# A change to a kernel

A Trainium2 kernel in raw Bass. Each change is traced through the code before it is run; then its result is given, and at the end why.

## The inputs

From the reference program:

~~~python
D_MODEL = 1024
BATCH = 1
SEQ = 512
DEPTH = 1
DEC_BATCH = 8
DEC_SEQ = 1
PAST_LEN = 256
PAGE_SIZE = 128
HEAD_DIM = 64
H_FOX = 8
H_NSA = 8
H_KV = 2
GQA_GROUP = H_NSA // H_KV
W_FOX = H_FOX * HEAD_DIM
W_NSA = H_NSA * HEAD_DIM
W_KV = H_KV * HEAD_DIM
D_FF = 2816
CMP_STRIDE = 16
CMP_LEN = 32
CMP_RATIO = CMP_LEN // CMP_STRIDE
CMP_HIDDEN = HEAD_DIM
SLC_LEN = 64
SLC_TOPN = 16
WINDOW = 512
ROPE_THETA = 10000.0
Q_BLOCK = 128
EPS = 1e-6
NEG = -1e30
FORCE_SCORE = 1e4
N_PAGES = PAST_LEN // PAGE_SIZE
N_POOL = (5 * DEC_BATCH * N_PAGES + 3) // 4
WIN_BUF = min(WINDOW, PAST_LEN)
IN_SPLITS = (W_FOX, W_FOX, W_FOX, H_FOX, W_NSA, 6 * W_KV, 3 * H_NSA)
IN_COLS = W_FOX * 3 + H_FOX + W_NSA + 6 * W_KV + 3 * H_NSA
kernel_name = 'hymba_fox_nsa_macaron_decode_step'
~~~

The reference program's inputs, by name, type and shape:

~~~text
x_prompt: float32 [1, 512, 1024]
x_sample: float32 [8, 1, 1024]
cache_fox_kv: float32 [1, 20, 128, 2, 8, 64]
cache_fox_logf: float32 [1, 20, 128, 8]
cache_nsa_kv: float32 [1, 20, 128, 4, 2, 64]
state_nsa_win_kv: float32 [1, 8, 256, 2, 2, 64]
page_table: int32 [8, 2]
g_ffn1_pre: float32 [1, 1024]
w_ffn1_gate: float32 [1, 1024, 2816]
w_ffn1_up: float32 [1, 1024, 2816]
w_ffn1_down: float32 [1, 2816, 1024]
g_ffn1_post: float32 [1, 1024]
g_mix_pre: float32 [1, 1024]
w_in: float32 [1, 1024, 2848]
b_fox_f: float32 [1, 8]
w_cmpk_1: float32 [1, 2048, 64]
w_cmpk_2: float32 [1, 64, 64]
pe_cmpk: float32 [1, 32, 64]
w_cmpv_1: float32 [1, 2048, 64]
w_cmpv_2: float32 [1, 64, 64]
pe_cmpv: float32 [1, 32, 64]
g_fox_out: float32 [1, 512]
g_nsa_out: float32 [1, 512]
w_out: float32 [1, 1024, 1024]
g_mix_post: float32 [1, 1024]
g_ffn2_pre: float32 [1, 1024]
w_ffn2_gate: float32 [1, 1024, 2816]
w_ffn2_up: float32 [1, 1024, 2816]
w_ffn2_down: float32 [1, 2816, 1024]
g_ffn2_post: float32 [1, 1024]
~~~

## The kernel

This version passes the check below. Parts that the changes do not touch are left out, as marked.

~~~python
from contextlib import ExitStack
import numpy as np
import concourse.bass as bass
from concourse import mybir
F32 = mybir.dt.float32
F32R = mybir.dt.float32r
BF16 = mybir.dt.bfloat16
I32 = mybir.dt.int32
ALU = mybir.AluOpType
ACT = mybir.ActivationFunctionType
AX = mybir.AxisListType
P = 128
D_MODEL, SEQ, DEC, PAST, PAGE = 1024, 512, 8, 256, 128
TOK = SEQ + DEC
HALF = TOK // 2
DH, HF, HN, HKV = 64, 8, 8, 2
D_FF = 2816
CMP_STRIDE, CMP_LEN = 16, 32
THETA, EPS, NEG = 10000.0, 1e-6, -1e30
KT = D_MODEL // P
# ... lines 21 to 24 left out
NPG = PAST // PAGE
NPAGE = DEC * NPG
N_POOL = (5 * NPAGE + 3) // 4
NEWK = PAST + 1
N_CMP = (SEQ - CMP_LEN) // CMP_STRIDE + 1
N_CMP_S = (PAST - CMP_LEN) // CMP_STRIDE + 1
XLEN = SEQ + DEC * PAST + CMP_LEN
# ... lines 32 to 37 stand in the diff
NPROJ = len(TILES)
ROPED = ("nq", "cmpk", "slck", "wink")
AUXED = ROPED + ("fg", "fv", "slcv", "winv")
STACKED = ("fq", "nq", "fk", "slck", "wink")
STORED = {5 + n: ("fox", n) for n in range(8)}
STORED.update({17: ("nsa", 0), 20: ("nsa", 1), 18: ("nsa", 2), 21: ("nsa", 3), 19: ("win", 0), 22: ("win", 1)})
# ... lines 44 to 46 left out
GAINS = ["ffn1_pre", "ffn1_post", "mix_pre", "out", "mix_post", "ffn2_pre", "ffn2_post"]
FFN_ITEMS = 2 * FT + 2 * 2 * KT
IT_PROJ = FFN_ITEMS
IT_OUT = IT_PROJ + NPROJ
IT_F2 = IT_OUT + KT
N_ITEMS = IT_F2 + FFN_ITEMS
FFN_STEPS = FFN_ITEMS // 2
def const_columns():
    at, out = 0, {}
# ... lines 56 to 67 left out
def transfers():
    out, k = [], 0
    for f in (1, 2):
        part = []
# ... lines 72 to 82 left out
def unit(v):
    if v < 4 * HF:
        return True, v // 4, 0, v % 4, v // 4
    w = v - 4 * HF
    return False, w // 8, (w // 4) % 2, w % 4, HF + w // 4
# ... lines 88 to 91 left out
        self.kind, self.g, self.size, before, gates = phase
# ... lines 93 to 107 left out
def layer_kernel(nc, I, O):
    with ExitStack() as ctx:
        made = {}
        def sem(name):
            if name not in made:
                made[name] = ctx.enter_context(nc.semaphore(name))
            return made[name]
# ... lines 115 to 126 left out
        class Region:
            def __init__(self, start, size):
                self.at, self.end = start, start + size
            def put(self, name, shape, dt):
                here = self.at
                size = int(np.prod(shape[1:])) * (2 if dt == BF16 else 4)
                self.at += -(-size // 32) * 32
                assert self.at <= self.end, (name, self.at, self.end)
                return nc.alloc_sbuf_tensor_at(name, shape, dt, offset=here)
        cc, ncol = const_columns()
        kept = cc["causal"][0]
        tile_b = TOK * 4
# ... lines 139 to 146 left out
        row_max = fixed.put("row_max", [P, 96], F32)
# ... lines 148 to 150 left out
        fk_new = fixed.put("fk_new", [P, 4, DEC], F32)
        nk_new = fixed.put("nk_new", [P, 2, DEC], F32)
        fq_new = fixed.put("fq_new", [P, 4, DEC], F32)
        nq_new = fixed.put("nq_new", [P, 4, DEC], F32)
        fg_new = fixed.put("fg_new", [P, DEC], F32)
        pages = fixed.put("pages", [1, NPAGE], I32)
        dense = Region(fixed.end, 3 * KT * tile_b + 8 * 4096)
        H = dense.put("H", [P, KT, TOK], F32)
        xh0 = dense.at
# ... lines 160 to 165 stand in the diff
        a0, asize = dense.end, base + room - dense.end
        ffn = Region(a0, asize)
# ... lines 168 to 176 left out
        att = Region(a0, asize)
        OT = att.put("OT", [P, 8, TOK], F32)
# ... lines 179 to 181 left out
        KST = att.put("KST", [P, 8, SEQ], F32R)
        v0 = att.at
        VT = att.put("VT", [P, QT, 512], F32)
        p0 = att.at
        PTS = att.put("PTS", [P, 2, QT, SEQ], F32)
        t0 = att.at
        TR = att.put("TR", [P, 4, TOK], F32)
        r0 = att.at
# ... lines 190 to 195 stand in the diff
        RS = rope.put("RS", [P, TOK], F32)
        fgr = Region(p0, 16384)
        LF = [fgr.put(f"LF{i}", [P, TOK], F32) for i in range(5)]
        cum_hi = fgr.put("cum_hi", [P, SEQ], BF16)
# ... lines 200 to 207 stand in the diff
        PC = cs.put("PC", [P, QT, HN, 32], F32)
        PCT = cs.put("PCT", [P, 2, SEQ], F32)
        cv = Region(v0, 8192)
        kc_new = cv.put("kc_new", [P, P], F32)
# ... lines 212 to 229 stand in the diff
        KW = dk.put("KW", [P, DEC, NEWK], F32)
        PZ[1] = dk.put("PZS", [P, NPG, DEC * ROWS], F32)
        OS = dk.put("OS", [ROWS, 2, DH], F32)
        dp = Region(p0, 16384)
        KD = dp.put("KD", [P, DEC, KCMP], F32)
        PZ[0] = dp.put("PZF", [P, NPG, DEC * ROWS], F32)
        LFS = dp.put("LFS", [ROWS, NEWK], F32)
# ... lines 237 to 258 left out
        ps = ctx.enter_context(nc.psum_tensor("ps", [P, 8, 512], F32))
# ... lines 260 to 275 left out
        def view(ap, start, dims):
            return bass.AP(ap.tensor, ap.offset + start, [list(ap.ap[0])] + dims)
# ... lines 278 to 292 left out
        w_hi, w_lo = sem("w_hi"), sem("w_lo")
        used = sem("items_used")
# ... lines 295 to 297 left out
        def splitter(eng, part):
            def write(k, par, slot, count, j, width):
                if not isinstance(k, int) or k >= 2:
                    eng.wait_ge(used, k - 1)
                if part == "hi":
                    eng.wait_ge(w_raw[slot], count)
                    nc.scalar.copy(WH[:, par, 0:width], RAW[:, slot, j, 0:width]).then_inc(w_hi, 1)
                else:
                    eng.wait_ge(w_hi, k + 1)
                    nc.vector.tensor_tensor(WL[:, par, 0:width], RAW[:, slot, j, 0:width],
                                            WH[:, par, 0:width], ALU.subtract).then_inc(w_lo, 1)
# ... lines 309 to 320 left out
        def stored_sem(j):
            name, n = STORED[j]
            if name == "nsa" and n < 2:
                return f"nsa{n}_stored"
            return f"r_stored{of_kind(j, ROPED) % 2}" if TILES[j] in ROPED else f"t_stored{j % 4}"
# ... lines 326 to 331 stand in the diff
            if run >= 2:
                eng.wait_ge(sem("att_pv"), run - 1)
# ... lines 334 to 337 left out
        def _(sp):
# ... lines 339 to 342 left out
            def stream(first, count):
                for d in range(first, first + count):
                    name, idx, k, n = dmas[d]
                    if d >= 2:
                        done = dmas[d - 2][2] + dmas[d - 2][3]
                        sp.wait_ge(w_hi, done)
                        sp.wait_ge(w_lo, done)
                    width = I["w_" + name].shape[-1]
                    sp.dma_start(RAW[:, d % 2, 0:n, 0:width], source(name, idx, n)).then_inc(w_raw[d % 2], 16)
            def stream_ffn(f, skip):
                for phase in ffn_phases():
# ... lines 354 to 359 left out
                    with sp.Fori(0, (size - 4) // 2) as i:
                        for j in (0, 1):
                            d = first + 2 + j
                            sp.wait_ge(w_hi, i * 4 + (k - 2 + 2 * j))
                            sp.wait_ge(w_lo, i * 4 + (k - 2 + 2 * j))
# ... lines 365 to 367 left out
            sp.dma_start(gains[:, :], I["gains"]).then_inc(sem("gains_in"), 16)
            sp.dma_start(H[:, 0:2, :], I["x"][:, 0:2, :]).then_inc(sem("x_in0"), 16)
            stream(0, 1)
            for q in range(1, 4):
                sp.dma_start(H[:, 2 * q:2 * q + 2, :], I["x"][:, 2 * q:2 * q + 2, :]).then_inc(
                    sem(f"x_in{q}"), 16)
            sp.dma_start(C[:, :], I["consts"][:, 0:kept]).then_inc(sem("consts_in"), 16)
            stream(1, 1)
            sp.dma_start(pages[:, :], I["pages"]).then_inc(sem("pages_in"), 16)
            sp.dma_start(O["win_old"], I["win_old"]).then_inc(sem("old_stored"), 16)
            stream_ffn(0, True)
            n_in = (NPROJ + 1) // 2
            mid = FFN_STEPS
# ... lines 381 to 436 stand in the diff
            sp.wait_ge(sem("old_stored"), 16)
        @block.scalar
        def _(act):
            split, split_behind = splitter(act, "hi")
# ... lines 441 to 448 left out
            def rstd(s, kind, factor, dst, done):
                act.wait_ge(sem(kind), since(kind, s, 1))
                e = 1 if factor == 4 else 0
                nc.scalar.activation(two(ST[:, 0, :]), halves(2), ACT.Ln, scale=factor / D_MODEL,
                                     bias=const("eps")[:, e:e + 1]).then_inc(sem(kind + "_ln"), 1)
                act.wait_ge(sem(kind + "_ln"), since(kind + "_ln", s, 1))
                nc.scalar.activation(dst, ST[:, 0, :], ACT.Exp, scale=-0.5).then_inc(sem(done), 1)
# ... lines 456 to 514 left out
            def store(j):
                if j in STORED:
                    name, n = STORED[j]
                    src = RO[:, of_kind(j, ROPED) % 2, :] if TILES[j] in ROPED else TR[:, j % 4, :]
                    act.dma_start(O[name][n], src).then_inc(sem(stored_sem(j)), 16)
# ... lines 520 to 538 left out
            def softplus():
                act.wait_ge(sem("lf_abs"), 1)
                nc.scalar.activation(LF[2][32:40, :], LF[1][32:40, :], ACT.Exp, scale=-1.0).then_inc(
                    sem("lf_exp"), 1)
                act.wait_ge(sem("lf_exp"), 1)
                nc.scalar.activation(LF[3][32:40, :], LF[2][32:40, :], ACT.Ln,
                                     bias=ones[32:40, 0:1]).then_inc(sem("lf_ln"), 1)
            def forget_out():
                act.wait_ge(sem("lf_done"), 1)
                act.dma_start(O["logf"], LF[4][32:40, :]).then_inc(sem("lf_stored"), 16)
                act.wait_ge(sem("new_cleared"), 1)
# ... lines 550 to 556 stand in the diff
                        stacks(j)
                        store(j)
# ... lines 559 to 565 left out
            def pair_out(t):
                act.wait_ge(sem("att_pv"), runs_of_pair(t)[-1] + 1)
                nc.scalar.copy(OT[:, t, 0:SEQ], ps[:, 6 + t % 2, :]).then_inc(sem("att_out"), 1)
            def attention(u0, u1, pairs):
                pairs = list(pairs)
                for v in range(u0, u1 + 3):
                    if v < u1:
                        W = P * (unit(v)[3] + 1)
# ... lines 574 to 580 stand in the diff
                    if w >= u0 and w % 2:
                        turn_out(act, nc.scalar.copy, w, "att_odd_out")
# ... lines 583 to 588 left out
            project(NB1, NPROJ)
            for n in (0, 1):
                act.wait_ge(sem(f"r_stored{n}"), max(stored_count(j) for j in STORED
                                                     if stored_sem(j) == f"r_stored{n}"))
            act.wait_ge(sem("nsa0_stored"), 16)
# ... lines 594 to 602 stand in the diff
                nc.scalar.copy(KCS[64 * kv:64 * kv + 64, kv, 0:32],
                               ps[64 * kv:64 * kv + 64, 0, 0:32]).then_inc(sem("kc_hi"), 1)
# ... lines 605 to 607 left out
            for h in range(HN):
                act.wait_ge(sem("cmp_scored"), h + 1)
# ... lines 610 to 612 left out
            nc.scalar.activation(PC[:, :, :, :], SCM[:, :, :, :], ACT.Exp).then_inc(sem("cmp_exp"), 1)
            for g in (0, 1):
                act.wait_ge(sem("cmp_back"), g + 1)
                nc.scalar.copy(PCT[:, g, :], ps[:, 6 + g, :]).then_inc(sem("cmp_pct"), 1)
            for n, (a, b) in enumerate(((0, NEWK), (0, NEWK), (0, NEWK), (NEWK, KCMP))):
# ... lines 618 to 620 left out
                nc.scalar.activation(dst[:, a:b], src, ACT.Exp, bias=dmax[:, n:n + 1],
                                     accum_out=dsum[:, n:n + 1]).then_inc(sem("d_exp"), 1)
            for n in range(3):
                act.wait_ge(sem("d_turned"), n + 1)
                for g in range(NPG):
                    act.wait_ge(sem(f"pz_cleared{n}"), 1)
                    q = nc.scalar.copy(view(PZ[n][:, g, :], 0, [[ROWS + HF, DEC], [1, HF]]),
# ... lines 628 to 633 stand in the diff
                    dst = OACC[:, g, :] if t == 0 else OSQ[:, t - 1, :]
                    if g == 1 and t > 0:
                        act.wait_ge(sem("oacc"), t)
                    nc.scalar.activation(dst, OT[:, 4 * g + t, :], ACT.Square).then_inc(sem("osq"), 1)
            for g in (0, 1):
                act.wait_ge(sem("oss"), g + 1)
                nc.scalar.activation(two(OR[:, g, :]), halves(2 + g), ACT.Ln, scale=1.0 / 512,
                                     bias=const("eps")[:, 0:1]).then_inc(sem("oss_ln"), 1)
                act.wait_ge(sem("oss_ln"), g + 1)
                nc.scalar.activation(OR[:, g, :], OR[:, g, :], ACT.Exp, scale=-0.5).then_inc(sem("orstd"), 1)
            for t in range(8):
                act.wait_ge(sem("onormed"), t + 1)
                nc.scalar.activation(XH[:, t, :], OT[:, t, :], ACT.Copy, scale=gain("out", t)).then_inc(
# ... lines 647 to 654 left out
            for t in range(KT):
                act.wait_ge(sem("mixed"), since("mixed", "c", t + 1))
                act.dma_start(O["y"][:, t, :], H[:, t, :]).then_inc(sem("y_stored"), 16)
        @block.vector
        def _(dve):
            split, split_behind = splitter(dve, "lo")
# ... lines 661 to 691 left out
            def ffn(f, s):
                def body(st):
                    k = st.M * 2 + IT_F[f]
                    if st.kind == "gu":
                        dve.wait_ge(used, k + 1)
# ... lines 697 to 699 left out
                        dve.wait_ge(used, k + 2)
# ... lines 701 to 711 left out
                    dve.wait_ge(used, k + 2)
# ... lines 713 to 727 left out
            def rope_part(j):
# ... lines 729 to 737 left out
                for i in before:
                    dve.wait_ge(sem(stored_sem(i)), stored_count(i))
                nc.vector.tensor_tensor(RO[:, r % 2, :], RC[:, :], RS[:, :], ALU.add).then_inc(sem("roped"), 1)
            def stacks(j):
# ... lines 742 to 749 left out
                for h in range(2):
                    part = slice(64 * h, 64 * h + 64)
# ... lines 752 to 761 left out
            def forget_arguments():
                r = slice(32, 32 + HF)
                bias = gains[r, KT * len(GAINS):KT * len(GAINS) + 1]
# ... lines 765 to 793 left out
            def project(j0, j1):
                for j in range(j0, j1 + 1):
                    if j < j1:
                        dve.wait_ge(used, IT_PROJ + j + 1)
                        if j >= 4:
                            old = j - 4
                            if old in STORED and TILES[old] not in ROPED:
                                dve.wait_ge(sem(stored_sem(old)), stored_count(old))
# ... lines 802 to 804 left out
                                dve.wait_ge(sem("turned_out"), 1)
                        nc.vector.tensor_tensor(two(TR[:, j % 4, :]), halves(j % 2), two(R1[:, :]),
# ... lines 807 to 814 stand in the diff
                        if j == 1:
                            forget_arguments()
# ... lines 817 to 824 left out
            def attention(u0, u1):
                for v in range(u0, u1 + 3):
# ... lines 827 to 833 stand in the diff
                        dve.wait_ge(sem("att_exp"), u + 1)
                        nc.vector.reciprocal(row_inv[:, u:u + 1], row_sum[:, u:u + 1]).then_inc(
                            sem("att_inv"), 1)
# ... lines 837 to 842 stand in the diff
            attention(0, 4 * HF)
# ... lines 844 to 853 stand in the diff
                nc.vector.tensor_tensor(KCS[64 - 64 * kv:128 - 64 * kv, kv, 0:32],
                                        ps[64 * kv:64 * kv + 64, 0, 0:32],
                                        KCS[64 * kv:64 * kv + 64, kv, 0:32], ALU.subtract).then_inc(
# ... lines 857 to 859 left out
            for h in range(HN):
# ... lines 861 to 875 left out
            link(nc.vector.reduce_sum(csum[:, :, :], PC[:, :, :, :], AX.X))
            link(nc.vector.reciprocal(csum[:, :, :], csum[:, :, :]))
            link(nc.vector.tensor_tensor(cinv[:, :, :], view(gates[:, :, :], 0, [[24, QT], [3, HN]]),
                                         csum[:, :, :], ALU.mult))
            link(nc.vector.tensor_tensor(PC[:, :, :, :], PC[:, :, :, :], by_row(cinv), ALU.mult))
            nc.vector.tensor_tensor(PC[:, :, :, :], PC[:, :, :, :], by_tile("cok"), ALU.mult).then_inc(
                sem("cmp_p"), 1)
# ... lines 883 to 907 stand in the diff
            link(nc.vector.reduce_sum(picked[:, :], GB[:, :, :], AX.X))
            link(nc.vector.tensor_copy(LFS[:, PAST:NEWK], picked[:, 3:4]))
            dve.wait_ge(sem("lf_in"), 16 * NPAGE)
            link(nc.vector.tensor_tensor_scan(CUMS[:, :], view(ones[0:ROWS, :], 0, [[0, NEWK]]), LFS[:, :],
                                              0.0, ALU.mult, ALU.add))
            dve.wait_ge(sem("kf_scored"), DEC)
            link(nc.vector.tensor_tensor(SC[0][:, :], ps[0:ROWS, 0, 0:NEWK], CUMS[:, :], ALU.subtract))
            nc.vector.reduce_max(dmax[:, 0:1], SC[0][:, :], AX.X, negate=True).then_inc(sem("d_max"), 1)
            for n, bank, a, b in ((1, 2, 0, NEWK), (3, 2, NEWK, KCMP), (2, 3, 0, NEWK)):
                dve.wait_ge(sem("d_scored"), bank - 1)
                nc.vector.reduce_max(dmax[:, n:n + 1], ps[0:ROWS, bank, a:b], AX.X, negate=True).then_inc(
# ... lines 919 to 943 left out
            link(nc.vector.tensor_tensor(EN[:, :, :], view(ps[0:ROWS, 0, :], 0, [[DH, HKV], [1, DH]]),
                                         view(const("is_kv")[0:ROWS, :], 0, [[1, HKV], [0, DH]]), ALU.mult))
            nc.vector.tensor_tensor(OS[:, 1, :], EN[:, 0, :], EN[:, 1, :], ALU.add).then_inc(sem("d_o"), 1)
            for g in (0, 1):
                dve.wait_ge(sem("d_ot"), g + 1)
                for j in (0, 1):
                    q = nc.vector.tensor_copy(
# ... lines 951 to 956 stand in the diff
                    if g + t > 1:
# ... lines 958 to 960 left out
            for t in range(9):
                if t < 8:
                    dve.wait_ge(sem("orstd"), t // 4 + 1)
                    nc.vector.tensor_tensor(OT[:, t, :], OT[:, t, :], OR[:, t // 4, :], ALU.mult).then_inc(
# ... lines 965 to 968 left out
            for t in range(KT):
                dve.wait_ge(used, IT_OUT + t + 1)
# ... lines 971 to 976 left out
        def _(pool):
# ... lines 978 to 1012 left out
            def attention(u0, u1):
                for u in range(u0, u1):
                    fox, h, br, i, _ = unit(u)
                    W = P * (i + 1)
# ... lines 1017 to 1020 left out
                    else:
                        c = 3 * h + 1 + br
                        nc.gpsimd.tensor_scalar(PR[:, u % 4, 0:W], PR[:, u % 4, 0:W], row_inv[:, u:u + 1],
                                                gates[:, i, c:c + 1], ALU.mult, ALU.mult).then_inc(
                            sem("att_scaled"), 1)
            ffn(0, "a")
# ... lines 1027 to 1041 stand in the diff
            for t in range(KT):
                accumulate("b", t, t % 2, t)
# ... lines 1044 to 1047 left out
        def _(pe):
            def ready(k):
                pe.wait_ge(w_hi, k + 1)
                pe.wait_ge(w_lo, k + 1)
            def products(par, n, xh, xl, slot, first=True, last=True, kt0=0, arrived=None):
# ... lines 1053 to 1062 left out
                q.then_inc(used, 1)
# ... lines 1064 to 1134 left out
            def project(j0, j1):
# ... lines 1136 to 1145 left out
                turn(j1 - 1)
            def scores(v):
                fox, h, br, i, _ = unit(v)
# ... lines 1149 to 1157 stand in the diff
                if fox:
                    nc.tensor.matmul(bank[:, 0:W], selb[:, h * P:h * P + P], cumb[:, 0:W],
                                     start=False, stop=False, skip_group_check=True)
                nc.tensor.matmul(bank[:, W - P:W], identb[:, :], causalb[:, :], start=False, stop=True,
                                 skip_group_check=True).then_inc(sem("att_scored"), 1)
            def turn_p(w):
                i = unit(w)[3]
# ... lines 1165 to 1171 left out
            def weigh(run, kb):
                fox, h, br, _, _ = unit(4 * run)
                t, j = (h // 2) + (0 if fox else 4), h % 2
                c = h * DH if fox else br * P + (h // 4) * DH
                if kb == 0:
                    pe.wait_ge(sem("att_even_out"), 2 * run + 2)
                    pe.wait_ge(sem("att_odd_out"), 2 * run + 2)
                    if t >= 2 and j == 0 and br == 0:
                        pe.wait_ge(sem("att_out"), t - 1)
                q = nc.tensor.matmul(ps[64 * j:64 * j + 64, 6 + t % 2, kb * P:SEQ], VT[:, kb, c:c + DH],
                                     PTS[:, run % 2, kb, kb * P:SEQ], start=kb == 0 and br == 0,
# ... lines 1183 to 1188 stand in the diff
                    if v < u1:
                        scores(v)
                    if v - 3 >= u0:
# ... lines 1192 to 1197 stand in the diff
            pe.wait_ge(sem("stack_lo"), of_kind(NB1, STACKED))
            pe.wait_ge(sem("projected"), NB1)
# ... lines 1200 to 1203 left out
            pe.wait_ge(sem("att_out"), 4)
            pe.wait_ge(sem("att_even_out"), 2 * HF)
            project(NB1, NPROJ)
            pe.wait_ge(sem("stack_lo"), of_kind(NPROJ, STACKED))
# ... lines 1208 to 1221 stand in the diff
                             start=True, stop=True).then_inc(sem("cmp_kv"), 1)
            pe.wait_ge(sem("cmp_gelu"), 2)
            nc.tensor.matmul(ps[0:32, 1, 0:P], HID[1][:, 0:32], W2[:, 1, :],
                             start=True, stop=True).then_inc(sem("cmp_kv"), 1)
            nc.tensor.matmul(ps[:, 2, 0:P], HID[1][:, 32:160], W2[:, 1, :],
# ... lines 1227 to 1231 left out
            for h in range(HN):
                if h >= 4:
                    pe.wait_ge(sem("cmp_sct"), h - 3)
                for part in (0, 1):
                    q = nc.tensor.matmul(ps[:, h % 4, :], KCS[:, h // 4, :], QST[:, h, part, :],
                                         start=part == 0, stop=part == 1)
                q.then_inc(sem("cmp_scored"), 1)
            pe.wait_ge(sem("cmp_sct"), HN)
            for i in range(QT):
                for g in (0, 1):
# ... lines 1242 to 1247 stand in the diff
                    q = nc.tensor.transpose(ps[:, 6 + g, i * P:i * P + P],
                                            PC[:, i, 4 * g:4 * g + 4, :].rearrange("p h n -> p (h n)"), ident)
# ... lines 1250 to 1256 stand in the diff
            for c in range(4):
                q = nc.tensor.matmul(ps[0:ROWS, 1, c * DEC:(c + 1) * DEC],
# ... lines 1259 to 1272 stand in the diff
                q = nc.tensor.matmul(ps[0:ROWS, 2, 0:KCMP], QBN[:, b * ROWS:(b + 1) * ROWS], KD[:, b, :],
                                     start=b == 0, stop=b == DEC - 1)
            q.then_inc(sem("d_scored"), 1)
            pe.wait_ge(sem("kw_in"), 16)
            pe.wait_ge(sem("kw_new"), 1)
            for b in range(DEC):
                q = nc.tensor.matmul(ps[0:ROWS, 3, 0:NEWK], QBN[:, b * ROWS:(b + 1) * ROWS], KW[:, b, :],
                                     start=b == 0, stop=b == DEC - 1)
            q.then_inc(sem("d_scored"), 1)
# ... lines 1282 to 1296 left out
            pe.wait_ge(sem("vf_in"), 16 * NPAGE)
# ... lines 1298 to 1303 left out
            pe.wait_ge(sem("vs_in"), 16 * NPAGE)
# ... lines 1305 to 1353 left out
        for part in range(3):
# ... lines 1355 to 1365 left out
def lay_out(x):
# ... lines 1367 to 1377 left out
    bias = np.zeros((P, 1), np.float32)
    bias[32:32 + HF, 0] = get("b_fox_f")[0]
    out["gains"] = np.concatenate(cols + [bias], axis=1)
    for f in (1, 2):
# ... lines 1382 to 1384 left out
        for g, size in enumerate(GROUPS):
            part = items(down[r:r + size * P])
# ... lines 1387 to 1389 left out
    fox = 3 * HF * DH
    nq = fox + HF
    kv = nq + HN * DH
# ... lines 1393 to 1400 left out
    w1, w2 = np.zeros((2, P, CMP_LEN, P), np.float32), np.zeros((P, 2, P), np.float32)
# ... lines 1402 to 1422 left out
OUTPUTS = {"y": (P, KT, TOK), "fox": (8, P, TOK), "logf": (HF, TOK), "nsa": (4, P, TOK), "win": (2, P, TOK),
           "win_old": (DEC * PAST, 2 * P)}
def kernel(**inputs):
# ... lines 1426 to 1429 left out
    I = {n: nc.dram_tensor(f"in_{n}", a.shape, mybir.dt.from_np(a.dtype), kind="ExternalInput").ap()
         for n, a in arrays.items()}
    O = {n: nc.dram_tensor(f"out_{n}", s, F32, kind="ExternalOutput").ap() for n, s in OUTPUTS.items()}
# ... lines 1433 to 1436 left out
    fox = got["fox"].reshape(2, HF, DH, TOK).transpose(3, 0, 1, 2)
    logf = got["logf"].T
    nsa = got["nsa"].reshape(4, HKV, DH, TOK).transpose(3, 0, 1, 2)
# ... lines 1440 to 1449 left out
~~~

## The check

Each version is built for the chip and then run in the instruction-level simulator with its race detector on. The run must end, and the outputs must be finite and agree with the reference within bounds. A version can fail by a data race, a semaphore race, a deadlock, NaN or inf, wrong values, a read of memory that it has not written, or a refusal by the build. The simulator fills memory that was never written with NaN and refuses most reads of bytes that still belong to an earlier tile. The race detector takes semaphore waits and drains, with what follows from them, as order. Queue order serves between TensorE's matmuls and transposes, except in the row-tile case below; on another engine it does not order a compute instruction's write after an earlier compute instruction's read, whatever the distance. It also counts as data races, when nothing orders them, two engines on one PSUM bank and 32-partition quadrant, reads included; two matmuls from different row tiles of one tiling mode into one bank and quadrant; and two Pool instructions in which different Q7 cores both read or both write the same 16 partitions, the cores being counted from each operand's start partition. A wait on an engine's compute instruction covers its earlier compute instructions. Most reads of SBUF or PSUM bytes last written under another tensor's name are refused, padding included.

## Change 1, to the kernel above

~~~diff
--- before.py
+++ after.py
@@ -32,6 +32,8 @@
 N_WIN = (XLEN - CMP_LEN) // CMP_STRIDE + 1
 KCMP = NEWK + N_CMP_S
 ROWS = DEC * HF
+KF_SLOTS = 5
+HID_FROM, HID_PER_UNIT = 52, 2
 TILES = (["fg"] + ["fq"] * 4 + ["fk"] * 4 + ["fv"] * 4
          + ["nq"] * 4 + ["cmpk", "slck", "wink", "cmpv", "slcv", "winv"])
 NB1 = 13
@@ -160,6 +162,7 @@
         XH = dense.put("XH", [P, KT, TOK], F32R)
         xl0 = dense.at
         XL = dense.put("XL", [P, KT, TOK], F32R)
+        w_at = dense.at
         RAW = dense.put("RAW", [P, 2, 2, KT * P], F32)
         WH = dense.put("WH", [P, 2, KT * P], F32R)
         WL = dense.put("WL", [P, 2, KT * P], F32R)
@@ -190,6 +193,8 @@
         PR = att.put("PR", [P, 4, SEQ], F32)
         att.at = r0 + 4 * tile_b
         v_new = att.put("v_new", [DEC, 768], F32)
+        HID = [att.put("HIDK", [P, N_WIN], F32), att.put("HIDV", [P, N_WIN], F32)]
+        W2 = att.put("W2", [P, 2, P], F32)
         rope = Region(r0, 4 * tile_b)
         RO = rope.put("RO", [P, 2, TOK], F32)
         RC = rope.put("RC", [P, TOK], F32)
@@ -200,8 +205,11 @@
         late = fgr.put("late", [P, P + HF * P], F32)
         W1 = [nc.alloc_sbuf_tensor_at("W1K", [P, CMP_LEN, P], F32, offset=xh0),
               nc.alloc_sbuf_tensor_at("W1V", [P, CMP_LEN, P], F32, offset=xl0)]
-        cx = Region(p0, 16384 + 4 * tile_b)
-        X = [cx.put("XK", [P, XLEN], F32), cx.put("XV", [P, XLEN], F32)]
+        stage = Region(w_at, 8 * 4096)
+        X = [stage.put("XK", [P, XLEN], F32), stage.put("XV", [P, XLEN], F32)]
+        QBF = stage.put("QBF", [P, 4, DEC * ROWS], F32)
+        QBN = stage.put("QBN", [P, DEC * ROWS], F32)
+        KF = Region(w_at, 2 * XLEN * 4).put("KF", [P, KF_SLOTS, 4, NEWK], F32)
         cs = Region(k0, 16384)
         SCT = cs.put("SCT", [P, 2, SEQ], F32)
         SCM = cs.put("SCM", [P, QT, HN, 32], F32)
@@ -212,18 +220,12 @@
         vc_new = cv.put("vc_new", [P, P], F32)
         KCS = cv.put("KCS", [P, 2, P], F32R)
         VCZ = cv.put("VCZ", [P, 4, P], F32)
-        HID = [cv.put("HIDK", [P, N_WIN], F32), cv.put("HIDV", [P, N_WIN], F32)]
-        pe_bias = cv.put("pe_bias", [P, 2], F32)
         cmax = cv.put("cmax", [P, QT, HN], F32)
         csum = cv.put("csum", [P, QT, HN], F32)
         cinv = cv.put("cinv", [P, QT, HN], F32)
-        W2 = cv.put("W2", [P, 2, P], F32)
         VF = [nc.alloc_sbuf_tensor_at("VF0", [P, 8, 512], F32, offset=xh0),
               nc.alloc_sbuf_tensor_at("VF1", [P, 8, 512], F32, offset=xl0)]
         dq = Region(q0, 32768)
-        KF = dq.put("KF", [P, 4, 4, NEWK], F32)
-        QBF = dq.put("QBF", [P, 4, DEC * ROWS], F32)
-        QBN = dq.put("QBN", [P, DEC * ROWS], F32)
         PZ = [None, None, dq.put("PZW", [P, NPG, DEC * ROWS], F32)]
         SC = [None, None, dq.put("SW", [ROWS, NEWK], F32)]
         dk = Region(k0, 16384)
@@ -326,6 +328,8 @@
         def stored_count(j):
             return 16 * (1 + sum(stored_sem(i) == stored_sem(j) for i in STORED if i < j))
         POST = {"a": "ffn1_post", "b": "mix_post", "c": "ffn2_post"}
+        def score_bank(v):
+            return v % 4 if unit(v)[0] else (v - 4 * HF) % 3
         def turn_out(eng, copy, w, name):
             _, _, _, i, run = unit(w)
             eng.wait_ge(sem("att_turned"), w + 1)
@@ -381,56 +385,59 @@
             stream(mid, 3)
             sp.wait_ge(sem("rstd"), since("rstd", "a", 1))
             sp.dma_start(late[:, :], I["consts"][:, kept:ncol]).then_inc(sem("late_in"), 16)
-            stream(mid + 3, n_in - 1)
+            stream(mid + 3, n_in - 3)
             sp.wait_ge(sem("pages_in"), 16)
             page = [sp.value_load(pages[0:1, n:n + 1], min_val=0, max_val=N_POOL - 1) for n in range(NPAGE)]
             sp.wait_ge(used, IT_OUT)
+            sp.wait_ge(w_hi, IT_OUT)
+            sp.wait_ge(w_lo, IT_OUT)
+            sp.dma_start(W2[:, :, :], I["w2"]).then_inc(sem("w2_in"), 16)
             for n in (0, 1):
-                sp.dma_start(W1[n][:, :, :], I["w1"][n]).then_inc(sem(f"w1_in{n}"), 16)
-            sp.wait_ge(sem("att_pv"), HF + 2 * HN)
-            sp.wait_ge(sem("att_out"), 8)
-            sp.dma_start(W2[:, :, :], I["w2"]).then_inc(sem("w2_in"), 16)
-            for name in sorted({stored_sem(j) for j in STORED}):
-                sp.wait_ge(sem(name), max(stored_count(j) for j in STORED if stored_sem(j) == name))
-            for n in (0, 1):
-                sp.dma_start(X[n][:, 0:SEQ], O["nsa"][n, :, 0:SEQ]).then_inc(sem(f"cmp_in{n}"), 16)
-                sp.dma_start(X[n][:, SEQ + DEC * PAST:XLEN], I["pe"][n]).then_inc(sem(f"cmp_in{n}"), 16)
+                sp.dma_start(W1[n][:, :, :], I["w1"][n]).then_inc(sem(f"cmp_in{n}"), 16)
                 for g in range(NPAGE):
                     sp.dma_start(X[n][:, SEQ + g * PAGE:SEQ + (g + 1) * PAGE],
                                  I["nsa_t"][bass.ds(page[g], 1), :, n, :].rearrange("a p n -> p (a n)")
                                  ).then_inc(sem(f"cmp_in{n}"), 16)
+                sp.dma_start(X[n][:, SEQ + DEC * PAST:XLEN], I["pe"][n]).then_inc(sem(f"cmp_in{n}"), 16)
+                sp.wait_ge(sem(f"nsa{n}_stored"), 16)
+                sp.dma_start(X[n][:, 0:SEQ], O["nsa"][n, :, 0:SEQ]).then_inc(sem(f"cmp_in{n}"), 16)
+            def fox_keys(b):
+                for h in range(NPG):
+                    sp.dma_start(KF[:, b % KF_SLOTS, :, h * PAGE:(h + 1) * PAGE],
+                                 I["fox_k"][bass.ds(page[b * NPG + h], 1)].rearrange("a p t n -> p (a t) n")
+                                 ).then_inc(sem(f"kf_in{b % KF_SLOTS}"), 16)
             sp.wait_ge(sem("cmp_hid"), 2)
+            for b in range(KF_SLOTS):
+                fox_keys(b)
+            for g in range(NPAGE):
+                sp.dma_start(VF[g // 8][:, g % 8, :],
+                             I["fox_v"][bass.ds(page[g], 1)].rearrange("a p n -> p (a n)")
+                             ).then_inc(sem("vf_in"), 16)
+            sp.wait_ge(sem("att_pv"), HF + 2 * HN)
+            for name in sorted({stored_sem(j) for j in STORED}):
+                sp.wait_ge(sem(name), max(stored_count(j) for j in STORED if stored_sem(j) == name))
             for g in range(NPAGE):
                 b, h = g // NPG, g % NPG
                 sp.dma_start(LFS[HF * b:HF * b + HF, h * PAGE:(h + 1) * PAGE],
                              I["fox_lf"][bass.ds(page[g], 1)].rearrange("a p n -> (a p) n")
                              ).then_inc(sem("lf_in"), 16)
+            for g in range(NPAGE):
+                b, h = g // NPG, g % NPG
                 sp.dma_start(KD[:, b, h * PAGE:(h + 1) * PAGE],
                              I["nsa_t"][bass.ds(page[g], 1), :, 2, :].rearrange("a p n -> p (a n)")
                              ).then_inc(sem("kd_in"), 16)
-            sp.wait_ge(sem("cmp_scored"), HN)
-            for b in range(4):
-                for h in range(NPG):
-                    sp.dma_start(KF[:, b, :, h * PAGE:(h + 1) * PAGE],
-                                 I["fox_k"][bass.ds(page[b * NPG + h], 1)].rearrange("a p t n -> p (a t) n")
-                                 ).then_inc(sem(f"kf_in{b}"), 16)
+            for b in range(KF_SLOTS, DEC):
+                sp.wait_ge(sem("kf_scored"), b + 1 - KF_SLOTS)
+                fox_keys(b)
             for g in range(NPAGE):
-                sp.dma_start(VF[g // 8][:, g % 8, :],
-                             I["fox_v"][bass.ds(page[g], 1)].rearrange("a p n -> p (a n)")
-                             ).then_inc(sem("vf_in"), 16)
                 sp.dma_start(VS[:, g, :],
                              I["nsa_v"][bass.ds(page[g], 1)].rearrange("a p n -> p (a n)")
                              ).then_inc(sem("vs_in"), 16)
             sp.dma_start(VW[:, :, :], I["win_v"]).then_inc(sem("vw_in"), 16)
             sp.wait_ge(sem("cmp_pv"), 4)
             sp.dma_start(KW[:, :, 0:PAST], I["win_k"]).then_inc(sem("kw_in"), 16)
-            for b in range(4, DEC):
-                sp.wait_ge(sem("kf_scored"), b - 3)
-                for h in range(NPG):
-                    sp.dma_start(KF[:, b % 4, :, h * PAGE:(h + 1) * PAGE],
-                                 I["fox_k"][bass.ds(page[b * NPG + h], 1)].rearrange("a p t n -> p (a t) n")
-                                 ).then_inc(sem(f"kf_in{b % 4}"), 16)
-            stream(mid + n_in + 2, KT // 2 - 2)
+            sp.wait_ge(sem("d_scored"), 2)
+            stream(mid + n_in, KT // 2)
             stream_ffn(1, False)
             sp.wait_ge(sem("y_stored"), 16 * KT)
             sp.wait_ge(sem("lf_stored"), 16)
@@ -550,7 +557,8 @@
                 nc.scalar.copy(fg_new[32:40, :], LF[4][32:40, SEQ:TOK]).then_inc(sem("lf_new"), 1)
             def project(j0, j1):
                 for j in range(j0, j1):
-                    split(IT_PROJ + j + 2)
+                    if j + 2 < NPROJ:
+                        split(IT_PROJ + j + 2)
                     act.wait_ge(sem("projected"), j + 1)
                     kind = TILES[j]
                     if kind != "fg" and kind not in ROPED:
@@ -574,7 +582,7 @@
                         act.wait_ge(sem("att_max"), v + 1)
                         if v >= 4:
                             act.wait_ge(sem("att_turned"), v - 3)
-                        nc.scalar.activation(PR[:, v % 4, 0:W], ps[:, v % 4, 0:W], ACT.Exp,
+                        nc.scalar.activation(PR[:, v % 4, 0:W], ps[:, score_bank(v), 0:W], ACT.Exp,
                                              bias=row_max[:, v:v + 1], accum_out=row_sum[:, v:v + 1]).then_inc(
                             sem("att_exp"), 1)
                     w = v - 3
@@ -594,9 +602,9 @@
             act.wait_ge(sem("stack_lo"), of_kind(NPROJ, STACKED))
             attention(4 * HF, 96, range(4, 8))
             for n in (0, 1):
-                act.wait_ge(sem("pe_bias"), n + 1)
-                nc.scalar.activation(HID[n][:, :], ps[:, 4 + n, 0:N_WIN], ACT.Gelu_apprx_tanh,
-                                     bias=pe_bias[:, n:n + 1]).then_inc(sem("cmp_gelu"), 1)
+                act.wait_ge(sem("hid_out"), n + 1)
+                nc.scalar.activation(HID[n][:, 0:N_WIN - 1], HID[n][:, 0:N_WIN - 1], ACT.Gelu_apprx_tanh,
+                                     bias=HID[n][:, N_WIN - 1:N_WIN]).then_inc(sem("cmp_gelu"), 1)
             act.wait_ge(sem("cmp_kv"), 1)
             act.wait_ge(sem("kc_cleared"), 1)
             for kv in range(HKV):
@@ -628,6 +636,8 @@
                                        ps[:, 4 + n % 2, g * ROWS:(g + 1) * ROWS].rearrange(
                                            "p (b h) -> p b h", b=DEC))
                 q.then_inc(sem("d_pz"), 1)
+            split(IT_OUT)
+            split(IT_OUT + 1)
             act.wait_ge(sem("o_all"), 2)
             for g in (0, 1):
                 for t in range(4):
@@ -807,8 +817,9 @@
                                                 ALU.mult).then_inc(sem("projected"), 1)
                     if j > j0 and TILES[j - 1] in ROPED:
                         rope_part(j - 1)
+                    if j < min(j1, NPROJ - 2):
+                        split(IT_PROJ + j + 2)
                     if j < j1:
-                        split(IT_PROJ + j + 2)
                         dve.wait_ge(sem("projected"), j + 1)
                         if TILES[j] not in ROPED:
                             stacks(j)
@@ -827,7 +838,7 @@
                     if v < u1:
                         W = P * (unit(v)[3] + 1)
                         dve.wait_ge(sem("att_scored"), v + 1)
-                        nc.vector.reduce_max(row_max[:, v:v + 1], ps[:, v % 4, 0:W], AX.X,
+                        nc.vector.reduce_max(row_max[:, v:v + 1], ps[:, score_bank(v), 0:W], AX.X,
                                              negate=True).then_inc(sem("att_max"), 1)
                     u = v - 1
                     if u0 <= u < u1:
@@ -837,6 +848,10 @@
                     w = v - 3
                     if w >= u0 and w % 2 == 0:
                         turn_out(dve, nc.vector.tensor_copy, w, "att_even_out")
+                    for n in (0, 1):
+                        if v == HID_FROM + (n + 1) * CMP_LEN // HID_PER_UNIT:
+                            dve.wait_ge(sem("cmp_hid"), n + 1)
+                            nc.vector.tensor_copy(HID[n][:, :], ps[:, 3, 0:N_WIN]).then_inc(sem("hid_out"), 1)
             project(0, NB1)
             dve.wait_ge(sem("lf_stored"), 16)
             dve.wait_ge(sem("lf_new"), 1)
@@ -844,10 +859,15 @@
             project(NB1, NPROJ)
             dve.wait_ge(sem("turned_out"), of_kind(NPROJ, ("fg", "fv", "slcv", "winv")))
             attention(4 * HF, 96)
-            for n in (0, 1):
-                dve.wait_ge(sem("cmp_hid"), n + 1)
-                nc.vector.tensor_copy(pe_bias[:, n:n + 1], ps[:, 4 + n, N_WIN - 1:N_WIN]).then_inc(
-                    sem("pe_bias"), 1)
+            dve.wait_ge(sem("qb_cleared"), 1)
+            for h in range(HF):
+                part = slice(64 * (h % 2), 64 * (h % 2) + 64)
+                kv = slice(64 * (h // 4), 64 * (h // 4) + 64)
+                nc.vector.tensor_copy(view(QBF[part, h // 2, :], h, [[ROWS + HF, DEC]]), fq_new[part, h // 2, :])
+                q = nc.vector.tensor_copy(view(QBN[kv, :], h, [[ROWS + HF, DEC]]), nq_new[part, h // 2, :])
+            q.then_inc(sem("qb_filled"), 1)
+            for b in range(KF_SLOTS):
+                nc.vector.tensor_copy(KF[:, b, :, PAST], fk_new[:, :, b]).then_inc(sem("kf_new"), 1)
             dve.wait_ge(sem("kc_hi"), HKV)
             dve.wait_ge(sem("kc_new"), 1)
             for kv in range(HKV):
@@ -883,25 +903,16 @@
             for t in range(4):
                 dve.wait_ge(sem("cmp_pv"), t + 1)
                 dve.wait_ge(sem("att_out"), 8)
-                nc.vector.tensor_tensor(OT[:, 4 + t, 0:SEQ], OT[:, 4 + t, 0:SEQ], ps[:, t, :],
+                nc.vector.tensor_tensor(OT[:, 4 + t, 0:SEQ], OT[:, 4 + t, 0:SEQ], ps[:, 1 + t, :],
                                         ALU.add).then_inc(sem("o_cmp"), 1)
-            dve.wait_ge(sem("qb_cleared"), 1)
-            for h in range(HF):
-                part = slice(64 * (h % 2), 64 * (h % 2) + 64)
-                kv = slice(64 * (h // 4), 64 * (h // 4) + 64)
-                nc.vector.tensor_copy(view(QBF[part, h // 2, :], h, [[ROWS + HF, DEC]]), fq_new[part, h // 2, :])
-                q = nc.vector.tensor_copy(view(QBN[kv, :], h, [[ROWS + HF, DEC]]), nq_new[part, h // 2, :])
-            q.then_inc(sem("qb_filled"), 1)
-            for b in range(4):
-                nc.vector.tensor_copy(KF[:, b, :, PAST], fk_new[:, :, b]).then_inc(sem("kf_new"), 1)
+            for b in range(KF_SLOTS, DEC):
+                dve.wait_ge(sem("kf_scored"), b + 1 - KF_SLOTS)
+                nc.vector.tensor_copy(KF[:, b % KF_SLOTS, :, PAST], fk_new[:, :, b]).then_inc(sem("kf_new"), 1)
             dve.wait_ge(sem("kc_new"), 1)
             nc.vector.tensor_copy(KD[:, :, PAST], nk_new[:, 0, :])
             nc.vector.tensor_copy(KD[:, :, NEWK:KCMP], view(kc_new[:, :], 0, [[16, DEC], [1, N_CMP_S]])).then_inc(
                 sem("kd_new"), 1)
             nc.vector.tensor_copy(KW[:, :, PAST], nk_new[:, 1, :]).then_inc(sem("kw_new"), 1)
-            for b in range(4, DEC):
-                dve.wait_ge(sem("kf_scored"), b - 3)
-                nc.vector.tensor_copy(KF[:, b % 4, :, PAST], fk_new[:, :, b]).then_inc(sem("kf_new"), 1)
             dve.wait_ge(sem("d_picked"), 1)
             link(nc.vector.tensor_tensor(GB[:, :, :], view(ps[0:ROWS, 1, :], 0, [[DEC, 4], [1, DEC]]),
                                          view(const("is_b")[0:ROWS, :], 0, [[0, 4], [1, DEC]]), ALU.mult))
@@ -951,6 +962,8 @@
                         OT[64 * j:64 * j + 64, 4 * g:4 * g + 4, SEQ:TOK],
                         view(ps[0:DH, 4 + g, :], j, [[2, 4], [HF, DEC]]))
                 q.then_inc(sem("o_all"), 1)
+            split(IT_OUT)
+            split(IT_OUT + 1)
             for g in (0, 1):
                 for t in range(1, 4):
                     dve.wait_ge(sem("osq"), 4 * g + t + 1)
@@ -1027,15 +1040,15 @@
             after("a")
             attention(0, 4 * HF)
             project(NB1, NPROJ)
+            pool.wait_ge(used, IT_OUT)
+            nc.gpsimd.memset(QBF[:, :, :], 0.0)
+            nc.gpsimd.memset(QBN[:, :], 0.0).then_inc(sem("qb_cleared"), 1)
             attention(4 * HF, 96)
             pool.wait_ge(sem("att_pv"), HF + 2 * HN)
             nc.gpsimd.memset(KCS[:, :, :].bitcast(F32), 0.0).then_inc(sem("kc_cleared"), 1)
             nc.gpsimd.memset(VCZ[:, :, :], 0.0).then_inc(sem("vc_cleared"), 1)
-            pool.wait_ge(sem("cmp_hid"), 2)
             nc.gpsimd.memset(PZ[0][:, :, :], 0.0).then_inc(sem("pz_cleared0"), 1)
             pool.wait_ge(sem("cmp_scored"), HN)
-            nc.gpsimd.memset(QBF[:, :, :], 0.0)
-            nc.gpsimd.memset(QBN[:, :], 0.0).then_inc(sem("qb_cleared"), 1)
             nc.gpsimd.memset(PZ[2][:, :, :], 0.0).then_inc(sem("pz_cleared2"), 1)
             pool.wait_ge(sem("cmp_pv"), 4)
             nc.gpsimd.memset(PZ[1][:, :, :], 0.0).then_inc(sem("pz_cleared1"), 1)
@@ -1149,9 +1162,10 @@
                 W = P * (i + 1)
                 n = max(W, 2 * P)
                 k = h if fox else 2 * br + h // 4
-                if v >= 4:
-                    pe.wait_ge(sem("att_exp"), v - 3)
-                bank = ps[:, v % 4, :]
+                banks = 4 if fox else 3
+                if v >= banks:
+                    pe.wait_ge(sem("att_exp"), v - banks + 1)
+                bank = ps[:, score_bank(v), :]
                 for part in (0, 1):
                     nc.tensor.matmul(bank[:, 0:n], QST[:, h, part, i * P:i * P + P], KST[:, k, 0:n],
                                      start=part == 0, stop=False, skip_group_check=True)
@@ -1183,6 +1197,18 @@
                                      stop=kb == QT - 1 and (fox or br == 1), skip_group_check=True)
                 if kb == QT - 1:
                     q.then_inc(sem("att_pv"), 1)
+            def windows(step):
+                for k in range(step * HID_PER_UNIT, (step + 1) * HID_PER_UNIT):
+                    n, j = k // CMP_LEN, k % CMP_LEN
+                    if j == 0:
+                        pe.wait_ge(sem(f"cmp_in{n}"), 16 * (3 + NPAGE))
+                        if n:
+                            pe.wait_ge(sem("hid_out"), 1)
+                    q = nc.tensor.matmul(ps[:, 3, 0:N_WIN], W1[n][:, j, :],
+                                         view(X[n][:, :], j, [[CMP_STRIDE, N_WIN]]),
+                                         start=j == 0, stop=j == CMP_LEN - 1)
+                    if j == CMP_LEN - 1:
+                        q.then_inc(sem("cmp_hid"), 1)
             def attention(u0, u1):
                 parts = [(run, kb) for run in range(u0 // 4, u1 // 4) for kb in range(QT)]
                 for v in range(u0, u1 + 3):
@@ -1192,6 +1218,8 @@
                         turn_p(v - 3)
                     if v >= 4 * parts[0][0] + 8:
                         weigh(*parts.pop(0))
+                    if HID_FROM <= v < HID_FROM + 2 * CMP_LEN // HID_PER_UNIT:
+                        windows(v - HID_FROM)
                 for run, kb in parts:
                     weigh(run, kb)
             project(0, NB1)
@@ -1208,14 +1236,6 @@
             pe.wait_ge(sem("projected"), NPROJ)
             pe.wait_ge(sem("turned_out"), of_kind(NPROJ, ("fg", "fv", "slcv", "winv")))
             attention(4 * HF, 96)
-            for n in (0, 1):
-                pe.wait_ge(sem(f"w1_in{n}"), 16)
-                pe.wait_ge(sem(f"cmp_in{n}"), 16 * (2 + NPAGE))
-                for j in range(CMP_LEN):
-                    q = nc.tensor.matmul(ps[:, 4 + n, 0:N_WIN], W1[n][:, j, :],
-                                         view(X[n][:, :], j, [[CMP_STRIDE, N_WIN]]),
-                                         start=j == 0, stop=j == CMP_LEN - 1)
-                q.then_inc(sem("cmp_hid"), 1)
             pe.wait_ge(sem("w2_in"), 16)
             pe.wait_ge(sem("cmp_gelu"), 1)
             nc.tensor.matmul(ps[:, 0, 0:N_WIN - 1], W2[:, 0, :], HID[0][:, 0:N_WIN - 1],
@@ -1242,6 +1262,15 @@
                     q = nc.tensor.transpose(ps[:, 4 + i // 2, (i % 2) * 256 + g * P:(i % 2) * 256 + g * P + P],
                                             SCT[:, g, i * P:i * P + P], ident)
             q.then_inc(sem("cmp_rows"), 1)
+            pe.wait_ge(sem("qb_filled"), 1)
+            for b in range(DEC):
+                pe.wait_ge(sem(f"kf_in{b % KF_SLOTS}"), 16 * NPG * (b // KF_SLOTS + 1))
+                pe.wait_ge(sem("kf_new"), b + 1)
+                for t in range(4):
+                    q = nc.tensor.matmul(ps[0:ROWS, 0, 0:NEWK], QBF[:, t, b * ROWS:(b + 1) * ROWS],
+                                         KF[:, b % KF_SLOTS, t, :], start=b + t == 0,
+                                         stop=b == DEC - 1 and t == 3)
+                q.then_inc(sem("kf_scored"), 1)
             pe.wait_ge(sem("cmp_p"), 1)
             for g in (0, 1):
                 for i in range(QT):
@@ -1250,7 +1279,7 @@
                 q.then_inc(sem("cmp_back"), 1)
             for t in range(4):
                 pe.wait_ge(sem("cmp_pct"), t // 2 + 1)
-                nc.tensor.matmul(ps[:, t, :], VCZ[:, t, :], PCT[:, t // 2, :], start=True, stop=True).then_inc(
+                nc.tensor.matmul(ps[:, 1 + t, :], VCZ[:, t, :], PCT[:, t // 2, :], start=True, stop=True).then_inc(
                     sem("cmp_pv"), 1)
             pe.wait_ge(sem("o_cmp"), 4)
             pe.wait_ge(sem("lf_new"), 1)
@@ -1259,14 +1288,6 @@
                                      const("pick")[0:64, c * ROWS:(c + 1) * ROWS], fg_new[0:64, :],
                                      start=True, stop=True)
             q.then_inc(sem("d_picked"), 1)
-            pe.wait_ge(sem("qb_filled"), 1)
-            for b in range(DEC):
-                pe.wait_ge(sem(f"kf_in{b % 4}"), 16 * NPG * (b // 4 + 1))
-                pe.wait_ge(sem("kf_new"), b + 1)
-                for t in range(4):
-                    q = nc.tensor.matmul(ps[0:ROWS, 0, 0:NEWK], QBF[:, t, b * ROWS:(b + 1) * ROWS],
-                                         KF[:, b % 4, t, :], start=b + t == 0, stop=b == DEC - 1 and t == 3)
-                q.then_inc(sem("kf_scored"), 1)
             pe.wait_ge(sem("kd_in"), 16 * NPAGE)
             pe.wait_ge(sem("kd_new"), 1)
             for b in range(DEC):
~~~

### Trace

1. Hunks in order.
- Constants: KF_SLOTS=5, HID_FROM=52, HID_PER_UNIT=2; `w_at` marks the start of RAW/WH/WL.
- Layout: HIDK, HIDV, W2 go after v_new in `att`. XK, XV, QBF, QBN and KF go over RAW/WH/WL. pe_bias is removed.
- `score_bank`: nsa scores use banks 0 to 2.
- SP: fewer prefetched transfers; W2, W1, X loads early; five KF slots; VF earlier; LFS/KD after att_pv; output weights after d_scored.
- Act: guarded split, new score bank, gelu in place in HID, late splits of IT_OUT and IT_OUT+1.
- DVE: guarded split, HID copies at v=68 and 84, QBF/QBN fill and kf_new 0 to 4 after attention, o_cmp from banks 1 to 4, kf_new 5 to 7 after o_cmp, late splits.
- Pool: QBF/QBN cleared after the projections; a cmp_hid wait is removed.
- PE: three nsa score banks, `windows` on bank 3, old window block removed, kf scoring moved ahead of cmp_p, cmp_pv in banks 1 to 4.

2. Does the overlay fit? XLEN = 512+2048+32 = 2592, so X is 10368 bytes each, 20736 for both. QBF is 4·512·4 = 8192, ending at 28928; QBN is 2048, ending at 30976, below 32768. KF is 5·4·257·4 = 20560, below its own limit of 20736. It fits and ends short of QBF. For `att` the growth is 672+672+1024 = 2368 bytes; the left-out fixed allocations prevent a total.

3. Can X loads hit weights still in use? SP waits `used`, `w_hi` and `w_lo` at IT_OUT, so both splitters have read RAW and PE has read WH/WL. The guards stop splits at item NPROJ-1: Act with `j + 2 < NPROJ`, DVE with j up to 20, giving item 22. Stream indices mid+3 through mid+n_in-1 bring exactly the remaining projection transfers. Pool clears QBF after `used` reaches IT_OUT, and PE's use follows w_hi and w_lo. This is ordered.

4. Are the X counts right? Per n: one W1, 16 pages, one pe, one nsa read is 19 transfers. PE waits `16 * (3 + NPAGE)` = 304 = 19·16. The nsa read follows `nsa{n}_stored` at 16, so the DRAM read is ordered after the store. The Trainium skill's DMA page says only the full increment count means that all data landed; the full total is what is waited.

5. Does the three-bank rotation hold? At v=32 the wait is att_exp 30 for bank 0, whose fox user v=28 needed 29; the intervening projection has its own waits. At v=35 the wait is 33, covering exp(32). At v=95 bank 0 waits for 93, covering exp(92). Exp(v-3) needs att_max(v-2) and att_turned up to v-6, both issued earlier. No cycle and no bank sharing.

6. Do the windows interlock with DVE? PE issues j=0,1 at v=52, ends n=0 at v=67 (cmp_hid 1), and at v=68 waits hid_out 1. DVE at v=68 passes att_scored 69, issued by PE before that windows call, then waits cmp_hid 1 and copies bank 3. For n=1, PE ends at v=83 and DVE copies at v=84, inside range(32, 99). HID column 160 is written by the copy before it serves as bias, and the gelu waits hid_out. Bank 3 is free of nsa scores. Closed.

7. Can DVE write KF over a live X? `KF[:, b, :, PAST]` for b 0 to 4 comes after attention, where DVE already met cmp_hid 2; DMA fills columns 0 to 255 only, beside column 256. SP also waits cmp_hid 2 before its KF and VF loads. No race.

8. Does the moved KF scoring get its new columns? PE now runs, after cmp_rows: `for b in range(DEC):`, with `pe.wait_ge(sem("kf_new"), b + 1)`. Only after all eight trips does it reach `pe.wait_ge(sem("cmp_p"), 1)`, cmp_back and the matmuls that increment cmp_pv.
- Trip b=0: kf_in0 ≥ 32, kf_new ≥ 1. DVE gives it before the kc_hi work.
- Trip b=4: kf_in4 ≥ 32, kf_new ≥ 5. The early loop `for b in range(KF_SLOTS)` gives exactly 5. kf_scored reaches 5.
- Trip b=5: kf_in0 ≥ 64, met because SP waits kf_scored 1 before reloading slot 0. kf_new ≥ 6 is also needed.

9. Who gives increment 6? `for b in range(KF_SLOTS, DEC):` on DVE. It stands after `for t in range(4):` with `dve.wait_ge(sem("cmp_pv"), t + 1)`. DVE is a single in-order program, so its t=0 wait for cmp_pv 1 comes first. cmp_pv is incremented only by PE's `nc.tensor.matmul(ps[:, 1 + t, :], VCZ...)`, placed after the stalled b=5 trip. Could another increment meet it? The printed kf_new increments total 5+3 = 8, equal to DEC and the last wait, with none from another engine. Could PE skip ahead? The Trainium skill's TensorE page says matmuls start and complete in program order, and only LDWEIGHTS is pulled ahead. PE waits on DVE for kf_new 6, while DVE waits on PE for cmp_pv 1: a cycle.

10. Does any earlier dependence stop the run first? Gelu, cmp_kv, cmp_scored and cmp_rows need nothing from KF. KD and LFS loading needs att_pv 24, which PE completes in attention. The first five KF trips need no cmp_pv. Thus the program reaches the cycle.

11. Late weights: the output stream waits d_scored 2, by which KF, QBF and QBN have all been read, so the late splits would overwrite safely. SP's third output transfer waits on the two new splits, which both engines issue. That part adds no fault, though the run would stop before it.

12. Weighing: the overlays and PSUM rotation are ordered by printed waits. The PE/DVE cycle at b=5 depends on no timing and holds on every schedule. The forecast is a deadlock, with PE held at kf_new 6 and DVE at cmp_pv 1.

Verdict before the run: it deadlocks (chance of passing: 3 in 100).

### Result

The version deadlocked.

~~~text
DeadlockException: Deadlock detected!
simulate(): machine quiescent with 33 timeline(s) still parked — deadlock:
  core 0 I-10275: parked on SemWait { wait: SyncWait { sync_type: semaphore, id: 218, ant_name: Some("kf_new"), wait_mode: sem_ge_imm, wait_value: Some(6), wait_reg: None }, receive_overhead_ns: 29 }
  core 0 I-1042: parked on SemWait { wait: SyncWait { sync_type: semaphore, id: 139, ant_name: Some("cmp_pv"), wait_mode: sem_ge_imm, wait_value: Some(4), wait_reg: None }, receive_overhead_ns: 0 }
  core 0 I-2402: parked on SemWait { wait: SyncWait { sync_type: semaphore, id: 187, ant_name: Some("cmp_back"), wait_mode: sem_ge_imm, wait_value: Some(1), wait_reg: None }, receive_overhead_ns: 8 }
[cut]
~~~

## Trying a fix

Steps 8 and 9 found it: I-10275 is PE at `kf_new` 6. I-1042 (`cmp_pv` 4, SP) and I-2402 (`cmp_back` 1, Act) wait downstream; DVE's line is cut. Increments 6 to 8 must precede DVE's `cmp_pv` wait, keeping PE's early scoring.

~~~diff
--- before.py
+++ after.py
@@ -901,4 +901,7 @@
             nc.vector.tensor_tensor(PC[:, :, :, :], PC[:, :, :, :], by_tile("cok"), ALU.mult).then_inc(
                 sem("cmp_p"), 1)
+            for b in range(KF_SLOTS, DEC):
+                dve.wait_ge(sem("kf_scored"), b + 1 - KF_SLOTS)
+                nc.vector.tensor_copy(KF[:, b % KF_SLOTS, :, PAST], fk_new[:, :, b]).then_inc(sem("kf_new"), 1)
             for t in range(4):
                 dve.wait_ge(sem("cmp_pv"), t + 1)
@@ -906,7 +909,4 @@
                 nc.vector.tensor_tensor(OT[:, 4 + t, 0:SEQ], OT[:, 4 + t, 0:SEQ], ps[:, 1 + t, :],
                                         ALU.add).then_inc(sem("o_cmp"), 1)
-            for b in range(KF_SLOTS, DEC):
-                dve.wait_ge(sem("kf_scored"), b + 1 - KF_SLOTS)
-                nc.vector.tensor_copy(KF[:, b % KF_SLOTS, :, PAST], fk_new[:, :, b]).then_inc(sem("kf_new"), 1)
             dve.wait_ge(sem("kc_new"), 1)
             nc.vector.tensor_copy(KD[:, :, PAST], nk_new[:, 0, :])
~~~

DVE now waits only for `kf_scored` 1 to 3, which PE gives from slots already filled, so `kf_new` reaches 8 before any `cmp_pv` wait. SP reloads slots 0 to 2 before its own `cmp_pv` wait. `kf_scored` also orders each column write after PE's read, and the count stays 8. The remaining risk is a fault in the later decode or output stages, which the stall hid; the printed waits there look sound. Chance of passing: 86 in 100.

The patched version passed the check.

The run confirms that the cycle is gone and that no later fault shows in the simulator; the patched version was not run on a chip. The patch cures the fault and gives up nothing of the change: `cmp_pv` already followed all the scoring on PE.

## Why change 1 failed

The rule comes from the code: each engine's waits stand in its own program order, and no other printed line increments `kf_new`, so an increment behind a wait on the consumer's later work never comes. A chip would hang too (not run); the skill's hang page names an unsatisfiable set of semaphore waits as a usual cause. In the earlier passing kernel PE scored these keys after `cmp_pv`, so DVE's later copies were reachable.

The trace in hindsight. The forecast of the trace was right, and steps 8 and 9 decided it. The recount holds: 19 transfers give 304, KF takes 20560 bytes, QBN ends at 30976, and the `kf_new` increments total 8. The `att` space sum in step 2 rested on left-out allocations; the build got through, which settles that doubt. The patched version keeps the early windows, the overlay and the three score banks, so its pass supports the closures of steps 3 to 7 in the simulator.

To carry over. When a change moves a consumer loop earlier on one engine, check for every trip, above all the first past the number of slots, that the producer's increment does not stand behind a wait on work the consumer's engine now issues later.
